# A change to a kernel

A Trainium2 kernel in raw Bass. Each change is traced through the code before it is run; then its result is given, and at the end why.

## The inputs

From the reference program:

~~~python
D_MODEL = 2048
BATCH = 1
SEQ = 256
DEPTH = 1
N_META = 16
CHUNK = 128
Q_BLOCK = 128
RET_HEADS = 8
RET_QK_DIM = 128
RET_V_DIM = 128
MLA_HEADS = 8
MLA_NOPE = 128
MLA_ROPE = 64
MLA_V = 128
MLA_Q_RANK = 512
MLA_KV_RANK = 256
D_MIX = RET_HEADS * RET_V_DIM + MLA_HEADS * MLA_V
IN_SIZES = (RET_HEADS * RET_QK_DIM, RET_HEADS * RET_QK_DIM, RET_HEADS * RET_V_DIM,
            RET_HEADS * RET_V_DIM, MLA_Q_RANK, MLA_KV_RANK, MLA_ROPE)
D_IN = sum(IN_SIZES)
D_FF = 5632
ROPE_THETA = 10000.0
EPS = 1e-6
kernel_name = "hymba_retnet_mla_macaron_sandwich"
_drawn_inputs = setup_inputs
def setup_inputs(seed: int = 0) -> dict:
    key = jax.random.key(seed)
    ks = jax.random.split(key, 24)
    L = DEPTH
    return {
        "x": jax.random.normal(ks[0], (BATCH, SEQ, D_MODEL), jnp.float32),
        "meta_tokens": jax.random.normal(ks[1], (N_META, D_MODEL), jnp.float32),
        "ffn1_pre_norm": _gain(ks[2], (L, D_MODEL)),
        "ffn1_w_gate": _normal(ks[3], (L, D_MODEL, D_FF), D_MODEL),
        "ffn1_w_up": _normal(ks[4], (L, D_MODEL, D_FF), D_MODEL),
        "ffn1_w_down": _normal(ks[5], (L, D_FF, D_MODEL), D_FF),
        "ffn1_post_norm": _gain(ks[6], (L, D_MODEL)),
        "mix_pre_norm": _gain(ks[7], (L, D_MODEL)),
        "w_in": _normal(ks[8], (L, D_MODEL, D_IN), D_MODEL),
        "ret_group_norm": _gain(ks[9], (L, RET_HEADS * RET_V_DIM)),
        "mla_q_norm": _gain(ks[10], (L, MLA_Q_RANK)),
        "mla_w_uq": _normal(ks[11], (L, MLA_Q_RANK, MLA_HEADS * (MLA_NOPE + MLA_ROPE)), MLA_Q_RANK),
        "mla_kv_norm": _gain(ks[12], (L, MLA_KV_RANK)),
        "mla_w_uk": _normal(ks[13], (L, MLA_KV_RANK, MLA_HEADS * MLA_NOPE), MLA_KV_RANK),
        "mla_w_uv": _normal(ks[14], (L, MLA_KV_RANK, MLA_HEADS * MLA_V), MLA_KV_RANK),
        "w_out": _normal(ks[15], (L, D_MIX, D_MODEL), D_MIX),
        "mix_post_norm": _gain(ks[16], (L, D_MODEL)),
        "ffn2_pre_norm": _gain(ks[17], (L, D_MODEL)),
        "ffn2_w_gate": _normal(ks[18], (L, D_MODEL, D_FF), D_MODEL),
        "ffn2_w_up": _normal(ks[19], (L, D_MODEL, D_FF), D_MODEL),
        "ffn2_w_down": _normal(ks[20], (L, D_FF, D_MODEL), D_FF),
        "ffn2_post_norm": _gain(ks[21], (L, D_MODEL)),
    }
def setup_inputs(seed=0):
    import zlib
    import numpy as np
    out = dict(_drawn_inputs(seed))
    spreads = {}
    factors = {'ffn1_pre_norm': 2.695,
     'ffn1_post_norm': 3.858,
     'ret_group_norm': 33.688,
     'mla_q_norm': 8.0,
     'mla_kv_norm': 8.0,
     'mix_post_norm': 11.242,
     'ffn2_pre_norm': 18.984,
     'ffn2_post_norm': 33.92}
    for name, (base, spread) in spreads.items():
        noise = np.random.default_rng([zlib.crc32(name.encode()), seed]).standard_normal(out[name].shape)
        drawn = base * np.exp(spread * noise) if base else spread * noise
        out[name] = __import__('jax').numpy.asarray(drawn.astype(out[name].dtype))
    for name, factor in factors.items():
        out[name] = (out[name] * factor).astype(out[name].dtype)
    return out
~~~

## The kernel

This version passes the check below. Parts that the changes do not touch are left out, as marked.

~~~python
from contextlib import ExitStack
import numpy as np
import concourse.bass as bass
from concourse import mybir
ACT = mybir.ActivationFunctionType
ALU = mybir.AluOpType
AX = mybir.AxisListType
F32 = mybir.dt.float32
F32R = mybir.dt.float32r
P = 128
DM, FF = 2048, 5632
REAL, META = 256, 16
TOK = REAL + META
KC = DM // P
HEADS, DH, ROPE = 8, 128, 64
Q_RANK, KV_RANK = 512, 256
QC, CC = Q_RANK // P, KV_RANK // P
EPS = 1e-6
MLA_SCALE = float(DH + ROPE) ** -0.5
PAIRS = HEADS // 2
# ... lines 21 to 24 left out
FFN_UNITS = 12 * SEGS
# ... lines 26 to 28 left out
U_FFN = (0, FFN_UNITS + PRE_UNITS + PAIRS * (PAIR_UNITS + OUT_UNITS))
U_PRE = FFN_UNITS
U_MIX = U_PRE + PRE_UNITS
U_ALL = U_FFN[1] + FFN_UNITS
C_RQ, C_RK, C_RV, C_RG = 0, 1024, 2048, 3072
C_CQ, C_CKV, C_KR = 4096, 4608, 4864
A_FFN = (0, 4 + 4 * SEGS + 4 + 4 * PAIRS)
A_MIX = 4 + 4 * SEGS
# ... lines 37 to 43 stand in the diff
GAINS = G_KV + CC
def pair_unit(p, j):
    if isinstance(p, int):
        return U_MIX + (j if p == 0 else PAIR_UNITS + 15 * (p - 1) + j)
    raise TypeError("give loops their own base")
def constants():
    pos = np.concatenate([META + np.arange(REAL), np.arange(META)]).astype(np.float32)
# ... lines 51 to 57 left out
    mask = np.zeros((2, P, TOK))
    mask[0, :, 0:P], mask[0, :, P:REAL] = tri, -1e30
    mask[1, :, P:REAL] = tri
    log_g = np.log(1.0 - 2.0 ** (-5.0 - np.arange(HEADS)))
# ... lines 62 to 65 left out
    dm = np.exp((META + n[None, :] - np.arange(META)[:, None])[None] * log_g[:, None, None]) * DH ** -0.5
    f = lambda a: np.ascontiguousarray(a, dtype=np.float32)
    return {
        "rope_ret": f(rope(DH)), "rope_mla": f(rope(ROPE)), "mask": f(mask),
        "decay": f(d.reshape(PAIRS, 2, P, 3 * P).transpose(0, 2, 1, 3)),
        "decay_meta": f(dm.reshape(PAIRS, 2, META, REAL).transpose(0, 2, 1, 3)),
        "ident": f(np.eye(P)),
    }
def build(nc, a, out):
    ctx = ExitStack()
    with ctx:
        def sb(name, shape, dt=F32):
            return ctx.enter_context(nc.sbuf_tensor(name, shape, dt))
        def sem(name):
            return ctx.enter_context(nc.semaphore(name))
# ... lines 81 to 89 left out
        tmp = sb("tmp", [P, 4, TOK])
        gains = sb("gains", [P, GAINS])
        ident = sb("ident_sb", [P, P])
        ones = sb("ones", [P, P])
        rope_ret = sb("rope_ret_sb", [P, 2, TOK])
        rope_mla = sb("rope_mla_sb", [P, 2, TOK])
        mask = sb("mask_sb", [P, 2, TOK])
        ssq = sb("ssq", [P, TOK])
# ... lines 98 to 104 stand in the diff
        cq_lo = sb("cq_lo", [P, QC, REAL], F32R)
        h = hT[:, :].rearrange("p (c n) -> p c n", c=KC)
        acc_t = acc[:, :].rearrange("p (c n) -> p c n", c=KC)
        sil, act = tmp[:, 0:2, :], tmp[:, 2:4, :]
        swap, prod, probs = tmp[:, 0, :], tmp[:, 1, :], tmp[:, 2:4, :]
# ... lines 110 to 123 left out
        MIX = TOK + 3 * REAL + 2 * 640 + 2 * 3 * P + 2 * REAL + 2 * TOK + QC * REAL
# ... lines 125 to 131 left out
        keep = carve(mix, 2 * TOK + QC * REAL, 2 * TOK + QC * REAL)[:, 0, :]
# ... lines 133 to 138 left out
        x_sb = acc[:, 0:2 * DM].rearrange("p (t d) -> p t d", t=2)
        meta_sb = mix[0:META, 0:DM]
        gain_rows = mix[0:GAINS, DM:DM + P]
        bank = [ctx.enter_context(nc.psum_tensor(f"bank{i}", [P, 512], F32)) for i in range(8)]
        spill = nc.dram_tensor("h_spill", (P, KC * TOK), F32).ap()
        gains_in = sem("gains_in")
        consts_in = sem("consts_in")
        tables_in = sem("tables_in")
# ... lines 147 to 150 left out
        unit_used = sem("unit_used")
        ones_set = sem("ones_set")
        gains_tr = sem("gains_tr")
        gains_ready = sem("gains_ready")
        x_tr = sem("x_tr")
        h_ready = sem("h_ready")
        post_scaled = sem("post_scaled")
        tile_done = sem("tile_done")
        tile_added = sem("tile_added")
        squared = sem("squared")
        pool_step = sem("pool_step")
# ... lines 162 to 168 stand in the diff
        up_scaled = sem("up_scaled")
        gate_scaled = sem("gate_scaled")
        silu_done = sem("silu_done")
# ... lines 172 to 223 left out
        def split_parts(u0, kind):
            if kind == "kr":
                src = slot(raw, u0, k=KC, n=KC * ROPE)
                hi, lo = (slot(r, u0, k=KC).rearrange("p k (r n) -> p k r n", r=2) for r in (w_hi, w_lo))
                return [(src, hi[:, :, r, :], lo[:, :, r, :]) for r in range(2)]
            if kind == "uq":
                src = slot(raw, u0, k=QC, n=QC * 384).rearrange("p k (h n) -> p k h n", h=2)
                hi, lo = (slot(r, u0, k=QC, n=QC * 384) for r in (w_hi, w_lo))
                cut = [(slice(0, DH), slice(0, 2 * DH)), (slice(DH, DH + ROPE), slice(2 * DH, 384))]
                return [(src[:, :, :, a_], *(x[:, :, b_].rearrange("p k (h n) -> p k h n", h=2) for x in (hi, lo)))
                        for a_, b_ in cut]
            n = CC * 256 if kind == "ukv" else UNIT
            return [tuple(x[:, u0 % SLOTS, 0:n] for x in (raw, w_hi, w_lo))]
        def pair_kind(j):
            return {8: "uq", 9: "ukv", 10: "ukv"}.get(j, "full")
        kt = {name: a[name].rearrange("(k p) n -> p k n", p=P) for name in
              ("ffn1_w_gate", "ffn1_w_up", "ffn1_w_down", "ffn2_w_gate", "ffn2_w_up",
               "ffn2_w_down", "w_in", "mla_w_uq", "mla_w_uk", "mla_w_uv", "w_out")}
        FILL = 32
        block = ctx.enter_context(nc.Block())
        @block.sync
        def _(sp):
            def load(u, u0, halves):
                if not (isinstance(u, int) and u < SLOTS):
                    sp.wait_ge(lo_ready, u - SLOTS + 1)
                for d, s in halves:
                    sp.dma_start(d, s).then_inc(raw_full[u0 % SLOTS], 16)
            def gate_up(u, u0, w, col, kh):
                v = slot(raw, u0, k=8)
                load(u, u0, [(v[:, 4 * i:4 * i + 4, :],
                              kt[w][:, 8 * kh + 4 * i:8 * kh + 4 * i + 4, bass.ds(col, 256)])
                             for i in range(2)])
            def down(u, u0, w, k0, k1, q):
                v = slot(raw, u0, k=4)
                load(u, u0, [(v[:, 2 * i:2 * i + 2, :], kt[w][:, bass.ds(k, 2), q * 512:q * 512 + 512])
                             for i, k in enumerate((k0, k1))])
            def ffn_loads(f, between=None):
                g, up, dn = (f"ffn{f + 1}_w_{x}" for x in ("gate", "up", "down"))
                U = U_FFN[f]
# ... lines 263 to 269 stand in the diff
                with sp.Fori(0, SEGS - 1) as i:
                    u0 = U + 8
                    u = sp.snap(i * 12 + u0)
                    col0 = sp.snap(i * SEG + SEG)
                    col1 = sp.snap(i * SEG + SEG + 256)
                    k0 = sp.snap(i * 4)
                    k1 = sp.snap(i * 4 + 2)
                    half(u, u0, col0)
                    for q in range(4):
                        down(u + 4 + q, u0 + 4 + q, dn, k0, k1, q)
                    half(u + 8, u0 + 8, col1)
                for q in range(4):
                    u = U + FFN_UNITS - 4 + q
                    down(u, u, dn, 4 * SEGS - 4, 4 * SEGS - 2, q)
            def pair_loads(u, u0, c256, c384, p2):
                for b, c in enumerate((C_RK, C_RQ, C_RV, C_RG)):
                    for kh in range(2):
                        gate_up(u + 2 * b + kh, u0 + 2 * b + kh, "w_in", c256[c], kh)
                v = slot(raw, u0 + 8, k=QC, n=QC * 384)
# ... lines 289 to 291 left out
                for j, w in enumerate(("mla_w_uk", "mla_w_uv")):
                    v = slot(raw, u0 + 9 + j, k=CC, n=CC * 256)
# ... lines 294 to 296 left out
                if not isinstance(p2, int):
                    sp.wait_ge(ret_masked, p2)
            sp.dma_start(meta_sb, a["meta_tokens"]).then_inc(x_in[0], 16)
            def x_loads(pieces):
# ... lines 301 to 308 stand in the diff
            v = slot(raw, u, k=KC, n=KC * ROPE)
            load(u, u, [(v[:, 8 * i:8 * i + 8, :], kt["w_in"][:, 8 * i:8 * i + 8, C_KR:C_KR + ROPE])
                        for i in range(2)])
            for b in range(2):
                for kh in range(2):
                    u = U_PRE + 3 + 2 * b + kh
                    gate_up(u, u, "w_in", C_CQ + 256 * b, kh)
            sp.wait_ge(h_ready, 2 * KC)
            sp.dma_start(spill, hT[:, :]).then_inc(spilled, 16)
            def decay_load(src_p):
                sp.dma_start(decay, a["decay"][src_p]).then_inc(decay_in, 16)
                sp.dma_start(decay_meta[0:META], a["decay_meta"][src_p]).then_inc(decay_in, 16)
            cols = {c: c for c in (0, C_RK, C_RV, C_RG)}
            pair_loads(U_MIX, U_MIX, cols, 0, 0)
            sp.wait_ge(lat_normed, 2)
            decay_load(0)
            with sp.Fori(0, PAIRS - 1) as i:
                u0 = U_MIX + PAIR_UNITS
                u = sp.snap(i * 15 + u0)
                cols = {c: sp.snap(i * 256 + (256 + c)) for c in (0, C_RK, C_RV, C_RG)}
                c384 = sp.snap(i * 384 + 384)
                p2 = sp.snap(i * 2 + 2)
                k0 = sp.snap(i * 2)
                k1 = sp.snap(i * 2 + HEADS)
                d0 = sp.snap(i * (P * 6 * P) + P * 6 * P)
                dm0 = sp.snap(i * (META * 2 * REAL) + META * 2 * REAL)
                pair_loads(u, u0, cols, c384, p2)
                dsrc = a["decay"].rearrange("a p h n -> (a p h n)")[bass.ds(d0, P * 6 * P)]
                sp.dma_start(decay, dsrc.rearrange("(p h n) -> p h n", p=P, h=2)).then_inc(decay_in, 16)
                msrc = a["decay_meta"].rearrange("a p h n -> (a p h n)")[bass.ds(dm0, META * 2 * REAL)]
                sp.dma_start(decay_meta[0:META], msrc.rearrange("(p h n) -> p h n", p=META, h=2)).then_inc(decay_in, 16)
# ... lines 340 to 344 left out
            sp.wait_ge(spilled, 16)
            sp.wait_ge(mix_ready, 4 * PAIRS)
            sp.dma_start(hT[:, :], spill).then_inc(reloaded, 16)
            ffn_loads(1)
            for b in range(4):
                for t in range(2):
                    sp.wait_ge(out_ready, 2 * b + t + 1)
                    sp.dma_start(out[t * P:(t + 1) * P, b * 512:(b + 1) * 512],
                                 raw[:, t, b * 512:(b + 1) * 512]).then_inc(stored, 16)
            sp.wait_ge(stored, 16 * 8)
        @block.gpsimd
        def _(pool):
            steps = [0]
            nc.gpsimd.memset(ones[:, :], 1.0).then_inc(ones_set, 1)
            nc.gpsimd.memset(eps, EPS).then_inc(ones_set, 1)
            nc.gpsimd.memset(ckv_hi[:, :, TOK:].bitcast(F32), 0.0).then_inc(pad_zero, 1)
            nc.gpsimd.memset(ckv_lo[:, :, TOK:].bitcast(F32), 0.0).then_inc(pad_zero, 1)
            def accumulate(src, c, last):
                if c == 0:
                    return
                n = src(c).shape[-1]
                so_far = src(0) if c == 1 else ssq[:, 0:n]
                if c > 1:
                    pool.wait_ge(pool_step, steps[0])
                add = nc.gpsimd.tensor_tensor(ssq[:, 0:n], so_far, src(c), ALU.add)
                if c == last:
                    add.then_inc(ssq_ready, 1)
                else:
                    add.then_inc(pool_step, 1)
                    steps[0] += 1
            def sum_output(norm, sq0, n):
                pool.wait_ge(ms_done, norm)
                for c in range(12):
                    pool.wait_ge(squared, sq0 + c + 1)
                    accumulate(lambda k: tmp[:, k % 4, 0:n], c, 11)
            def sum_residual(norm, sq0, n):
                if norm:
                    pool.wait_ge(ms_done, norm)
                for c in range(KC):
                    pool.wait_ge(squared, sq0 + c + 1)
                    accumulate(lambda k: acc_t[:, k, 0:n], c, KC - 1)
            def add_to_residual(stage, n):
                for c in range(KC):
                    pool.wait_ge(post_scaled, KC * stage + c + 1)
                    nc.gpsimd.tensor_tensor(h[:, c, 0:n], h[:, c, 0:n], acc_t[:, c, 0:n], ALU.add).then_inc(h_ready, 1)
            sum_residual(0, 0, TOK)
            sum_output(1, 16, TOK)
            add_to_residual(0, TOK)
            sum_residual(2, 32, TOK)
# ... lines 394 to 400 left out
        def _(act_e):
            def copy(o, i):
                return nc.scalar.activation(o, i, ACT.Copy)
            def split(u, u0, kind="full", filled=0):
                act_e.wait_ge(raw_full[u0 % SLOTS], filled + FILL * (u0 // SLOTS + 1))
                if not (isinstance(u, int) and u < SLOTS):
                    act_e.wait_ge(unit_used, u - SLOTS + 1)
                for src, hi, _ in split_parts(u0, kind):
                    last = copy(hi, src)
# ... lines 410 to 417 stand in the diff
                nc.scalar.activation(hn_hi[:, c, 0:n], h[:, c, 0:n], ACT.Copy, scale=gains[:, g:g + 1]).then_inc(hn_hi_done, 1)
            def square_residual(c, n):
                nc.scalar.activation(acc_t[:, c, 0:n], h[:, c, 0:n], ACT.Square).then_inc(squared, 1)
            def residual_operand(stage, n):
                for c in range(KC):
                    operand_hi(stage, c, n)
                    square_residual(c, n)
            def square_output(stage, q, n):
                for i in range(4):
                    c = 4 * q + i
                    if q < 3 or i == 3:
                        act_e.wait_ge(acc_ready, A_DONE[stage] + q + 1)
                    else:
                        act_e.wait_ge(tile_added, 3 * stage + i + 1)
                    if c == KC - 1:
                        act_e.wait_ge(ssq_ready, 2 * stage + 2)
                    elif q > 0:
                        act_e.wait_ge(pool_step, POOL_OUT[stage] + max(c - 4, 1))
                    nc.scalar.activation(tmp[:, i, 0:n], acc_t[:, c, 0:n], ACT.Square).then_inc(squared, 1)
            def ffn(f, n, tail):
                U = U_FFN[f]
# ... lines 439 to 447 left out
                for j in range(2 - f, 8):
                    split(U + j + 2, U + j + 2)
# ... lines 450 to 457 left out
                with act_e.Fori(0, SEGS - 1) as i:
                    u0 = U + 8
# ... lines 460 to 462 left out
                    for j in range(12):
                        split(u + (j + 2), u0 + j + 2, filled=filled)
# ... lines 465 to 471 left out
                        if j == 11:
                            act_hi(c0 + 2, 1)
# ... lines 474 to 479 stand in the diff
                        square_output(stage, q - 1, n)
                square_output(stage, 3, n)
                if stage < 2:
                    tail(u + 4)
            def swap_halves(index, src, n, width):
# ... lines 485 to 487 left out
                for b in range(P // width):
                    o = b ^ 1
                    last = copy(swap[b * width:(b + 1) * width, 0:n], src[o * width:(o + 1) * width, 0:n])
                last.then_inc(swapped, 1)
            def pair_projections(j, u, r0, h0, first):
# ... lines 493 to 508 left out
                if j == 9:
                    for c in range(2):
                        copy(mla_k[:, c, :], bank[(3, 0)[c]][:, 0:TOK]).then_inc(mk_ready, 1)
                    for c in range(2):
# ... lines 513 to 515 left out
                        copy(ret_v[0:META, c, REAL:], b[0:META, REAL:3 * P]).then_inc(v_ready, 1)
            def attention(j, h0, m0):
# ... lines 518 to 522 left out
                if j == 2:
                    exps(h0)
                    for c in range(2):
                        act_e.wait_ge(ret_ms, h0 + c + 1)
                        nc.scalar.activation(ret_rs[:, c, :], bank[4 + 2 * c][:, 0:REAL], ACT.Sqrt, bias=eps, scale=1.0 / DH).then_inc(ret_std, 1)
# ... lines 528 to 539 left out
            def exps(hd):
                for t in range(2):
                    act_e.wait_ge(neg_max, hd * 2 + (t + 1))
                    nc.scalar.activation(probs[:, t, :], probs[:, t, :], ACT.Exp, bias=small[:, 4 + t:5 + t],
                                         accum_out=small[:, 6 + t:7 + t]).then_inc(exp_done, 1)
            def probs_copy(hd):
                act_e.wait_ge(probs_tr, hd + 1)
                copy(sc[:, 0, 0:3 * P], bank[5][:, 0:3 * P])
                copy(sc[0:META, 0, 3 * P:640], bank[7][0:META, 0:REAL]).then_inc(probsT_ready, 1)
            def mix_hi_ret(h0, m0, c):
                act_e.wait_ge(ret_f, h0 + c + 1)
                copy(dn_hi[:, c, 0:REAL], ret_o[:, c, :]).then_inc(mix_hi_done, 1)
            def mix_hi_mla(hd, c):
# ... lines 553 to 568 stand in the diff
                if c == 0:
                    act_e.wait_ge(gains_ready, 1)
                operand_hi(0, c, TOK)
            split(3, 3)
# ... lines 573 to 576 left out
            def tail1(u):
                split(u + 2, u + 2, kind="kr" if u + 2 == U_PRE + 2 else "full")
# ... lines 579 to 585 left out
            def latent_std(index, rank, n):
                act_e.wait_ge(lat_ms, index + 1)
                nc.scalar.activation(rstd[:, 0:n], bank[7][:, 0:n], ACT.Sqrt, bias=eps, scale=1.0 / rank).then_inc(lat_std, 1)
            def latent_hi(before, tiles, n, f, dst):
                for c in range(tiles):
                    act_e.wait_ge(lat_normed, before + c + 1)
                    copy(dst[:, c, 0:n], f[:, c, 0:n]).then_inc(lat_hi_done, 1)
            for j in range(1, PRE_UNITS):
                u = U_PRE + j
# ... lines 595 to 634 left out
            def tail2(u):
                if u + 2 <= last:
                    split(u + 2, u + 2)
# ... lines 638 to 644 left out
        def _(pe):
            mm = nc.tensor.matmul
            def mm3(o, w, wl, x, xl, first, last):
                mm(o, w, x, start=first, stop=False)
                mm(o, w, xl, start=False, stop=False)
                return mm(o, wl, x, start=False, stop=last)
            def first_unit(u, u0, kh, banks, n, fine, after=None):
# ... lines 652 to 654 left out
                for k in range(8):
                    kk = 8 * kh + k
                    pe.wait_ge(hn_ready, fine + kk + 1)
                    for c in range(2):
                        cs = slice(c * P, (c + 1) * P)
                        last = mm3(bank[banks[c]][:, 0:n], wh[:, k, cs], wl[:, k, cs],
                                   hn_hi[:, kk, 0:n], hn_lo[:, kk, 0:n], kk == 0, kk == KC - 1)
                    if k == 7:
# ... lines 663 to 673 stand in the diff
                        last = mm3(bank[banks[c]][:, 0:n], wh[:, k, cs], wl[:, k, cs],
                                   hn_hi[:, kk, 0:n], hn_lo[:, kk, 0:n], kk == 0, kk == KC - 1)
                last.then_inc(unit_used, 1)
            def down_unit(u, u0, q, n, tiles=False, second=None):
# ... lines 678 to 684 left out
                for i, ks in parts:
# ... lines 686 to 690 left out
                        cs = slice(i * P, (i + 1) * P)
                        last = mm3(o, wh[:, k, cs], wl[:, k, cs], dn_hi[:, k, 0:n], dn_lo[:, k, 0:n],
                                   k == 0, k == 3)
# ... lines 694 to 707 stand in the diff
                A = A_FFN[f] + 4
                for j in range(8):
                    banks = ((0, 1), (2, 3), (4, 5), (6, 7))[j // 2]
                    if j < 2:
                        first_unit(U + j, U + j, j, banks, n, 2 * KC * f, after if f == 0 else None)
                        continue
                    if j == 2 and f == 0:
                        pe.wait_ge(gains_in, 16 * 8)
                        pe.wait_ge(h_ready, KC)
                        nc.tensor.transpose(bank[7][:, 0:GAINS], gain_rows, ident[0:GAINS, 0:GAINS]).then_inc(gains_tr, 1)
                    if j == 5:
                        if f == 0:
# ... lines 720 to 727 stand in the diff
                    c0 = pe.snap(i * 4 + (ch + 4))
                    a0 = pe.snap(i * 4 + A)
                    for j in range(4):
# ... lines 731 to 735 left out
                        proj_unit(u + j, u0 + j, j % 2, ((0, 1), (2, 3))[j // 2], n)
# ... lines 737 to 748 left out
                    for j in range(4):
                        if j == 0:
                            pe.wait_ge(acc_ready, a0 + 3)
                        proj_unit(u + (8 + j), u0 + 8 + j, j % 2, ((4, 5), (6, 7))[j // 2], n)
# ... lines 753 to 760 left out
            def pair_projections(j, u, u0, r0, h0, p0):
# ... lines 762 to 769 left out
                if j == 8:
                    pe.wait_ge(lo_ready, u + 9)
                    pe.wait_ge(vT_ready, h0 + 2)
                    pe.wait_ge(lat_ready, CC + QC)
# ... lines 774 to 803 left out
                if j == 10:
# ... lines 805 to 807 left out
                    for r in range(3):
# ... lines 809 to 815 left out
                        ts = slice(r * P, (r + 1) * P)
# ... lines 817 to 824 left out
            def attention(g, h0, r0, p1):
                if g == 0:
                    pe.wait_ge(rotated, r0 + 4)
                    pe.wait_ge(v_ready, h0 + 2)
                    for c in range(2):
# ... lines 830 to 833 left out
                        mm(m[0:META, 0:REAL], k[:, REAL:TOK], q, start=True, stop=True).then_inc(ret_scores, 1)
# ... lines 835 to 840 left out
                if g == 2:
                    for c in range(2):
                        pe.wait_ge(ret_sq_done, h0 + c + 1)
                        mm(bank[4 + 2 * c][:, 0:REAL], ones[:, :], ret_sq[:, c, :], start=True, stop=True).then_inc(ret_ms, 1)
# ... lines 845 to 854 left out
            def mla_s(h0, c, r0, p1):
                pe.wait_ge(mk_ready, h0 + 2)
                pe.wait_ge(rotated, r0 + 5)
                rows = slice(64 * c, 64 * c + 64)
                for t in range(2):
                    ts = slice(t * P, (t + 1) * P)
                    b = bank[(5, 7)[t]][:, 0:TOK]
                    mm(b, mla_q[:, c, ts], mla_k[:, c, :], start=True, stop=False)
                    mm(b, mla_qr[rows, ts], mla_kr[rows, :], start=False, stop=True).then_inc(mla_scores, 1)
            def mla_t(hd):
# ... lines 865 to 867 left out
                tr(bank[5][:, P:REAL], probs[:, 1, 0:P], ident[:, :])
                tr(bank[5][:, REAL:3 * P], probs[:, 1, P:REAL], ident[:, :])
                tr(bank[7][0:META, 0:P], probs[:, 0, REAL:TOK], ident[:, :])
                tr(bank[7][0:META, P:REAL], probs[:, 1, REAL:TOK], ident[:, :]).then_inc(probs_tr, 1)
            def mla_o(h0, c):
# ... lines 873 to 875 left out
                values(bank[4 + 2 * c], (mla_v[:, 0, cs], mla_v[:, 1, cs]), mla_v[0:META, 2, cs],
                       sc[:, 0, :]).then_inc(mla_out, 1)
            pe.wait_ge(consts_in, 32)
            nc.tensor.transpose(bank[0][:, 0:KC], gain_rows[0:KC, :], ident[0:KC, 0:KC]).then_inc(gains_tr, 1)
            def transpose_x(c):
# ... lines 881 to 883 left out
                if c >= X_AHEAD:
                    pe.wait_ge(h_ready, c - X_AHEAD + 1)
                cs = slice(c * P, (c + 1) * P)
                for t in range(2):
                    nc.tensor.transpose(b[:, t * P:(t + 1) * P], x_sb[:, t, cs], ident[:, :])
                nc.tensor.transpose(b[:, REAL:TOK], meta_sb[:, cs], ident[0:META, 0:META]).then_inc(x_tr, 1)
            for c in range(X_AHEAD):
                transpose_x(c)
            pe.wait_ge(gains_ready, 1)
# ... lines 893 to 898 stand in the diff
            pe.wait_ge(lo_ready, u + 1)
            wh, wl = slot(w_hi, u, k=KC), slot(w_lo, u, k=KC)
            for k in range(KC):
                last = mm3(bank[2][:, 0:TOK], wh[:, k, :], wl[:, k, :], hn_hi[:, k, :], hn_lo[:, k, :],
                           k == 0, k == KC - 1)
            last.then_inc(unit_used, 1)
# ... lines 905 to 911 stand in the diff
                    last = mm(bank[7][:, 0:n], ones[:, :], lat_sq[:, c, 0:n], start=(c == 0), stop=(c == tiles - 1))
                last.then_inc(lat_ms, 1)
            for j in range(PAIR_UNITS):
# ... lines 915 to 921 stand in the diff
                    pe.wait_ge(lat_read, CC + 2)
                if j == 3:
                    pe.wait_ge(lat_std, 1)
                    latent_sum(CC, QC, REAL)
# ... lines 926 to 960 left out
            for g in range(7):
                attention(g, HEADS - 2, 1 + 5 * (PAIRS - 1), PAIRS)
            pe.wait_ge(mix_ready, 4 * PAIRS)
            for q in range(4):
                if q > 1:
                    pe.wait_ge(acc_ready, a0 + q - 1)
# ... lines 967 to 975 stand in the diff
                    pe.wait_ge(h_ready, 3 * KC + c + 1)
                    for t in range(2):
                        tr = nc.tensor.transpose(bank[4 * t + b][:, i * P:(i + 1) * P], h[:, c, t * P:(t + 1) * P], ident[:, :])
                        if i == 3:
                            tr.then_inc(out_tr, 1)
        @block.vector
        def _(dve):
            tt, stt, ts = nc.vector.tensor_tensor, nc.vector.scalar_tensor_tensor, nc.vector.tensor_scalar
            class Own:
                n, turn, per = 0, None, 0
                def wait(self):
                    dve.wait_ge(dve_step, self.n if self.turn is None else self.turn * self.per + self.n)
                def step(self, ins):
                    ins.then_inc(dve_step, 1)
                    self.n += 1
            own = Own()
            def split(u, u0, kind="full"):
                dve.wait_ge(hi_ready, u + 1)
                for src, hi, lo in split_parts(u0, kind):
                    last = tt(lo, src, hi.bitcast(F32), ALU.subtract)
                last.then_inc(lo_ready, 1)
            def add_group(u, q, ready, n):
# ... lines 998 to 1000 left out
                for i in range(4):
                    c = 4 * q + i
                    b = bank[(4 if q % 2 == 0 else 0) + i][:, 0:n]
                    last = tt(acc_t[:, c, 0:n], acc_t[:, c, 0:n], b, ALU.add)
                last.then_inc(acc_ready, 1)
            def last_units(stage, u, tail):
                n = (TOK, REAL, REAL)[stage]
                for q in range(3):
                    tail(u + q)
                    add_group(u + q, q, A_DONE[stage] + q - 3, n)
                tail(u + 3)
                dve.wait_ge(acc_ready, A_DONE[stage])
                for i in range(4):
                    if i < 3:
                        dve.wait_ge(tile_done, 3 * stage + i + 1)
                    else:
                        dve.wait_ge(unit_used, u + 4)
                    t = acc_t[:, 12 + i, 0:n]
# ... lines 1019 to 1045 stand in the diff
                U = U_FFN[f]
                ch = 44 * f
                A = A_FFN[f] + 4
                def gate_scale(u, c0, first_bank):
                    dve.wait_ge(unit_used, u + 1)
                    for c in range(2):
                        if not (isinstance(c0, int) and c0 + c < 2):
                            dve.wait_ge(act_done, c0 + c - 1)
                        tt(sil[:, c, 0:n], bank[first_bank + c][:, 0:n], r_pre[:, 0:n], ALU.mult).then_inc(gate_scaled, 1)
                def up_times(u, c0, first_bank):
                    dve.wait_ge(unit_used, u + 1)
                    for c in range(2):
                        if not (isinstance(c0, int) and c0 + c < 2):
                            dve.wait_ge(act_ready, c0 + c - 1)
                        tt(act[:, c, 0:n], bank[first_bank + c][:, 0:n], r_pre[:, 0:n], ALU.mult).then_inc(up_scaled, 1)
                    for c in range(2):
                        dve.wait_ge(silu_done, c0 + c + 1)
                        dve.wait_ge(up_scaled, c0 + c + 1)
                        tt(act[:, c, 0:n], sil[:, c, 0:n], act[:, c, 0:n], ALU.mult).then_inc(act_done, 1)
                def act_lo(c0, half):
                    for c in range(2):
                        dve.wait_ge(act_hi_done, c0 + c + 1)
                        k = 2 * half + c
                        tt(dn_lo[:, k, 0:n], act[:, c, 0:n], dn_hi[:, k, 0:n].bitcast(F32), ALU.subtract).then_inc(act_ready, 1)
# ... lines 1070 to 1102 left out
            def rotate(index, src, n, table, dst, factor=None):
# ... lines 1104 to 1106 left out
                own.wait()
                last = tt(dst, prod[:, 0:n], swap[:, 0:n], ALU.add)
                if factor is not None:
                    own.step(last)
                    own.wait()
# ... lines 1112 to 1114 left out
            def pair_projections(j, u, r0, h0, p0):
# ... lines 1116 to 1121 left out
                if j == 5:
                    dve.wait_ge(unit_used, u + 6)
                    for c in range(2):
                        tt(ret_vT[:, c, :], bank[c][:, 0:TOK], r_pre[:, :], ALU.mult).then_inc(vT_ready, 1)
                if j == 7:
                    dve.wait_ge(unit_used, u + 8)
                    for c in range(2):
                        tt(ret_gate[:, c, :], bank[2 + c][:, 0:REAL], r_pre[:, 0:REAL], ALU.mult).then_inc(rg_scaled, 1)
                if j == 8:
                    rotate(r0 + 4, bank[2], REAL, rope_mla, mla_qr)
                if j == 10:
# ... lines 1133 to 1135 left out
                    nc.vector.tensor_copy(mla_v[0:META, 2, :], bank[3][0:META, 0:REAL]).then_inc(mv_ready, 1)
            def attention(j, h0, p0):
                if j == 0:
                    dve.wait_ge(decay_in, p0 * 32 + 32)
                    for c in range(2):
                        dve.wait_ge(ret_scores, h0 + c + 1)
                        tt(sc[:, c, 0:3 * P], bank[4 + 2 * c][:, 0:3 * P], decay[:, c, :], ALU.mult)
                        tt(sc[0:META, c, 3 * P:640], bank[5 + 2 * c][0:META, 0:REAL], decay_meta[0:META, c, :], ALU.mult).then_inc(ret_masked, 1)
# ... lines 1144 to 1155 left out
            def softmax(hd):
                for t in range(2):
                    b = bank[(5, 7)[t]][:, 0:TOK]
                    dve.wait_ge(mla_scores, hd * 2 + (t + 1))
                    own.step(stt(out=probs[:, t, :], in0=b, scalar=MLA_SCALE, in1=mask[:, t, :], op0=ALU.mult, op1=ALU.add))
                    own.wait()
                    own.step(nc.vector.reduce_max(small[:, 2 + t:3 + t], probs[:, t, :], AX.X))
                    own.wait()
                    ts(small[:, 4 + t:5 + t], small[:, 2 + t:3 + t], -1.0, None, ALU.mult).then_inc(neg_max, 1)
                for t in range(2):
                    dve.wait_ge(exp_done, hd * 2 + (t + 1))
                    own.step(nc.vector.reciprocal(small[:, 10 + t:11 + t], small[:, 6 + t:7 + t]))
                    own.wait()
                    ts(probs[:, t, :], probs[:, t, :], small[:, 10 + t:11 + t], None, ALU.mult).then_inc(probs_ready, 1)
            def group_norm(h0, p0, c):
                dve.wait_ge(ret_std, h0 + c + 1)
                dve.wait_ge(gate_ready, h0 + c + 1)
                own.step(nc.vector.reciprocal(ret_rs[:, c, :], ret_rs[:, c, :]))
                own.wait()
                own.step(tt(ret_o[:, c, :], ret_o[:, c, :], ret_rs[:, c, :], ALU.mult))
                own.wait()
                stt(out=ret_o[:, c, :], in0=ret_o[:, c, :], scalar=small[:, 8 + c:9 + c], in1=ret_gate[:, c, :],
                    op0=ALU.mult, op1=ALU.mult).then_inc(ret_f, 1)
                dve.wait_ge(mix_hi_done, p0 * 4 + (c + 1))
                tt(dn_lo[:, c, 0:REAL], ret_o[:, c, :], dn_hi[:, c, 0:REAL].bitcast(F32), ALU.subtract).then_inc(mix_ready, 1)
# ... lines 1181 to 1192 stand in the diff
                    nc.vector.tensor_copy(h[:, c, :], bank[2 + c % X_AHEAD][:, 0:TOK]).then_inc(h_ready, 1)
                if c >= 2:
                    operand_lo(0, c - 2, TOK)
            split(3, 3)
            dve.wait_ge(gains_tr, 2)
            ts(gains[:, G_POST[0]:G_POST[0] + KC], bank[7][:, G_POST[0]:G_POST[0] + KC], 0.5, None, ALU.mult)
            ts(gains[:, G_POST[2]:G_POST[2] + KC], bank[7][:, G_POST[2]:G_POST[2] + KC], 0.5, None, ALU.mult)
            nc.vector.tensor_copy(gains[:, G_PRE[1]:G_POST[2]], bank[7][:, G_PRE[1]:G_POST[2]])
            nc.vector.tensor_copy(gains[:, G_RET:GAINS], bank[7][:, G_RET:GAINS]).then_inc(gains_ready, 1)
            def tail1(u):
                split(u + 2, u + 2, kind="kr" if u + 2 == U_PRE + 2 else "full")
# ... lines 1204 to 1206 left out
            dve.wait_ge(tables_in, 48)
            def latent_read(u, before, tiles, n, banks, f):
                dve.wait_ge(unit_used, u + 1)
                for c in range(tiles):
                    tt(f[:, before + c, 0:n], bank[banks[c]][:, 0:n], r_pre[:, 0:n], ALU.mult).then_inc(lat_read, 1)
            def latent_norm(index, before, tiles, n, f, gain, hi, lo):
                dve.wait_ge(lat_std, index + 1)
                own.step(nc.vector.reciprocal(rstd[:, 0:n], rstd[:, 0:n]))
                own.wait()
                for c in range(tiles):
                    stt(out=f[:, c, 0:n], in0=f[:, c, 0:n], scalar=gains[:, gain + c:gain + c + 1],
                        in1=rstd[:, 0:n], op0=ALU.mult, op1=ALU.mult).then_inc(lat_normed, 1)
                for c in range(tiles):
                    dve.wait_ge(lat_hi_done, before + c + 1)
                    tt(lo[:, c, 0:n], f[:, c, 0:n], hi[:, c, 0:n].bitcast(F32), ALU.subtract).then_inc(lat_ready, 1)
# ... lines 1222 to 1233 left out
            own.wait()
# ... lines 1235 to 1295 left out
~~~

## The check

Each version is built for the chip and then run in the instruction-level simulator with its race detector on. The run must end, and the outputs must be finite and agree with the reference within bounds. A version can fail by a data race, a semaphore race, a deadlock, NaN or inf, wrong values, a read of memory that it has not written, or a refusal by the build. The simulator fills memory that was never written with NaN and refuses most reads of bytes that still belong to an earlier tile.

## Change 1, to the kernel above

~~~diff
--- before.py
+++ after.py
@@ -37,7 +37,7 @@
 A_DONE = tuple(a + 4 + 4 * (n - 1) for a, n in ((A_FFN[0], SEGS), (A_MIX, PAIRS), (A_FFN[1], SEGS)))
 POOL_OUT = (14, 38, 62)
 X_AHEAD = 6
-UNIT_AT_CHUNK = (0, 6, 12)
+UNIT_AT_CHUNK = (3, 8, 13)
 G_PRE, G_POST = (0, 2 * KC, 4 * KC), (KC, 3 * KC, 5 * KC)
 G_RET = 6 * KC
 G_Q, G_KV = G_RET + HEADS, G_RET + HEADS + QC
@@ -98,7 +98,7 @@
         rstd = sb("rstd", [P, TOK])
         r_pre = sb("r_pre", [P, TOK])
         small = sb("small", [P, 16])
-        eps = small[:, 0:1]
+        eps, root = small[:, 0:1], small[:, 12:15]
         ckv_hi = sb("ckv_hi", [P, CC, 3 * P], F32R)
         ckv_lo = sb("ckv_lo", [P, CC, 3 * P], F32R)
         cq_hi = sb("cq_hi", [P, QC, REAL], F32R)
@@ -162,7 +162,9 @@
         ssq_ready = sem("ssq_ready")
         ms_done = sem("ms_done")
         std_done = sem("std_done")
-        rstd_done = sem("rstd_done")
+        diag_done = sem("diag_done")
+        spread = sem("spread")
+        r_kept = sem("r_kept")
         dve_step = sem("dve_step")
         hn_hi_done = sem("hn_hi_done")
         hn_ready = sem("hn_ready")
@@ -263,7 +265,7 @@
                 def half(u, u0, col, between=None):
                     for j, (w, kh) in enumerate(((g, 0), (g, 1), (up, 0), (up, 1))):
                         gate_up(u + j, u0 + j, w, col, kh)
-                        if between is not None and j < 2:
+                        if between is not None and j < 3:
                             between(j)
                 half(U, U, 0, between)
                 half(U + 4, U + 4, 256)
@@ -301,8 +303,20 @@
                 for i in pieces:
                     cs = slice(i * 512, (i + 1) * 512)
                     sp.dma_start(x_sb[:, :, cs], a["x"].rearrange("(t p) d -> p t d", p=P)[:, :, cs]).then_inc(x_in[i], 16)
+            def beside_first_units(j):
+                if j < 2:
+                    x_loads(((1, 2), (3,))[j])
+                    return
+                for name, at0, rows in (("ffn1_post_norm", G_POST[0], KC), ("mix_pre_norm", G_PRE[1], KC),
+                                        ("mix_post_norm", G_POST[1], KC), ("ffn2_pre_norm", G_PRE[2], KC),
+                                        ("ffn2_post_norm", G_POST[2], KC), ("ret_group_norm", G_RET, HEADS),
+                                        ("mla_q_norm", G_Q, QC), ("mla_kv_norm", G_KV, CC)):
+                    sp.dma_start(gain_rows[at0:at0 + rows, :],
+                                 a[name].rearrange("o (c p) -> (o c) p", p=P)).then_inc(gains_in, 16)
+                for t, name in ((rope_ret, "rope_ret"), (rope_mla, "rope_mla"), (mask, "mask")):
+                    sp.dma_start(t[:, :, :], a[name].rearrange("t p n -> p t n")).then_inc(tables_in, 16)
             x_loads((0,))
-            ffn_loads(0, between=lambda j: x_loads(((1, 2), (3,))[j]))
+            ffn_loads(0, between=beside_first_units)
             for kh in range(2):
                 gate_up(U_PRE + kh, U_PRE + kh, "w_in", C_CKV, kh)
             u = U_PRE + 2
@@ -410,8 +424,10 @@
                 last.then_inc(hi_ready, 1)
             def std(norm, n):
                 act_e.wait_ge(ms_done, norm + 1)
-                dst = rstd if norm % 2 else r_pre
-                nc.scalar.activation(dst[:, 0:n], bank[7][:, 0:n], ACT.Sqrt, bias=eps, scale=1.0 / DM).then_inc(std_done, 1)
+                last = nc.scalar.activation(root[:, 0:2], bank[7][:, 0:2], ACT.Sqrt, bias=eps, scale=1.0 / DM)
+                if n == TOK:
+                    last = nc.scalar.activation(root[0:META, 2:3], bank[7][0:META, 2:3], ACT.Sqrt, bias=small[0:META, 0:1], scale=1.0 / DM)
+                last.then_inc(std_done, 1)
             def operand_hi(stage, c, n):
                 act_e.wait_ge(h_ready, stage * KC + c + 1)
                 g = G_PRE[stage] + c
@@ -474,6 +490,7 @@
                 last_units(2 * f, U + FFN_UNITS - 4, tail)
             def last_units(stage, u, tail):
                 n = (TOK, REAL, REAL)[stage]
+                nc.scalar.activation(small[:, 15:16], eps, ACT.Sqrt)
                 for q in range(4):
                     tail(u + q)
                     if q > 0:
@@ -553,16 +570,7 @@
                 act_e.wait_ge(mla_out, hd + 1)
                 copy(dn_hi[:, 2 + c, 0:REAL], bank[4 + 2 * c][:, 0:REAL]).then_inc(mix_hi_done, 1)
             act_e.dma_start(ident[:, :], a["ident"]).then_inc(consts_in, 16)
-            for name, at0, rows in (("ffn1_pre_norm", G_PRE[0], KC), ("ffn1_post_norm", G_POST[0], KC),
-                                    ("mix_pre_norm", G_PRE[1], KC), ("mix_post_norm", G_POST[1], KC),
-                                    ("ffn2_pre_norm", G_PRE[2], KC), ("ffn2_post_norm", G_POST[2], KC),
-                                    ("ret_group_norm", G_RET, HEADS), ("mla_q_norm", G_Q, QC),
-                                    ("mla_kv_norm", G_KV, CC)):
-                act_e.dma_start(gain_rows[at0:at0 + rows, :], a[name].rearrange("o (c p) -> (o c) p", p=P)
-                                ).then_inc(consts_in if at0 == 0 else gains_in, 16)
-            act_e.dma_start(rope_ret[:, :, :], a["rope_ret"].rearrange("t p n -> p t n")).then_inc(tables_in, 16)
-            act_e.dma_start(rope_mla[:, :, :], a["rope_mla"].rearrange("t p n -> p t n")).then_inc(tables_in, 16)
-            act_e.dma_start(mask[:, :, :], a["mask"].rearrange("t p n -> p t n")).then_inc(tables_in, 16)
+            act_e.dma_start(gain_rows[0:KC, :], a["ffn1_pre_norm"].rearrange("o (c p) -> (o c) p", p=P)).then_inc(consts_in, 16)
             for c in range(KC):
                 if c in UNIT_AT_CHUNK:
                     split(UNIT_AT_CHUNK.index(c), UNIT_AT_CHUNK.index(c))
@@ -663,11 +671,13 @@
                         last.then_inc(unit_used, 1)
                     if after is not None:
                         after(kk)
-            def proj_unit(u, u0, kh, banks, n):
+            def proj_unit(u, u0, kh, banks, n, between=None):
                 pe.wait_ge(lo_ready, u + 1)
                 wh, wl = slot(w_hi, u0, k=8), slot(w_lo, u0, k=8)
                 last = None
                 for c in range(2):
+                    if c == 1 and between is not None:
+                        between()
                     for k in range(8):
                         kk = 8 * kh + k
                         cs = slice(c * P, (c + 1) * P)
@@ -694,14 +704,25 @@
                     if tiles and i < 3:
                         last.then_inc(tile_done, 1)
                 last.then_inc(unit_used, 1)
+            def token_tiles(n):
+                return [(0, P), (P, REAL), (REAL, TOK)][:3 if n == TOK else 2]
             def feature_sum(norm, n):
                 pe.wait_ge(ssq_ready, norm + 1)
-                last = mm(bank[7][:, 0:n], ones[:, :], ssq[:, 0:n], start=True, stop=norm % 2 == 0)
-                if norm % 2:
-                    for i in range(4):
-                        pe.wait_ge(squared, KC * norm + 12 + i + 1)
-                        last = mm(bank[7][:, 0:n], ones[:, :], tmp[:, i, 0:n], start=False, stop=i == 3)
+                terms = 5 if norm % 2 else 1
+                for k in range(terms):
+                    if k > 0:
+                        pe.wait_ge(squared, KC * norm + 12 + k)
+                    src = ssq if k == 0 else tmp[:, k - 1, :]
+                    for t, (t0, t1) in enumerate(token_tiles(n)):
+                        last = mm(bank[7][0:t1 - t0, t:t + 1], src[:, t0:t1], ones[:, 0:1], start=k == t == 0,
+                                  stop=k == terms - 1, skip_group_check=True)
                 last.then_inc(ms_done, 1)
+            def spread_factor(norm, n):
+                pe.wait_ge(diag_done, norm + 1)
+                for t0, t1 in token_tiles(n):
+                    last = mm(bank[7][:, t0:t1], ones[0:t1 - t0, :], rstd[0:t1 - t0, t0:t1], start=t0 == 0,
+                              stop=True, skip_group_check=True)
+                last.then_inc(spread, 1)
             def ffn(f, n, after=None):
                 U = U_FFN[f]
                 ch = 44 * f
@@ -720,8 +741,9 @@
                             pe.wait_ge(gains_ready, 2)
                         feature_sum(4 * f, n)
                     if j == 6:
-                        pe.wait_ge(std_done, 4 * f + 1)
-                    proj_unit(U + j, U + j, j % 2, banks, n)
+                        pe.wait_ge(r_kept, 2 * f + 1)
+                    proj_unit(U + j, U + j, j % 2, banks, n,
+                              between=(lambda: spread_factor(4 * f, n)) if j == 5 else None)
                 with pe.Fori(0, SEGS - 1) as i:
                     u0 = U + 8
                     u = pe.snap(i * 12 + u0)
@@ -893,6 +915,7 @@
             pe.wait_ge(ones_set, 2)
             ffn(0, TOK, after=lambda kk: transpose_x(kk + X_AHEAD) if kk + X_AHEAD < KC else None)
             feature_sum(1, TOK)
+            spread_factor(1, TOK)
             for j in range(2):
                 first_unit(U_PRE + j, U_PRE + j, j, (0, 1), TOK, KC)
             u = U_PRE + 2
@@ -905,7 +928,8 @@
             for j in range(4):
                 if j == 2:
                     feature_sum(2, TOK)
-                proj_unit(U_PRE + 3 + j, U_PRE + 3 + j, j % 2, ((3, 4), (5, 6))[j // 2], REAL)
+                proj_unit(U_PRE + 3 + j, U_PRE + 3 + j, j % 2, ((3, 4), (5, 6))[j // 2], REAL,
+                          between=(lambda: spread_factor(2, TOK)) if j == 2 else None)
             def latent_sum(before, tiles, n):
                 for c in range(tiles):
                     pe.wait_ge(lat_sqd, before + c + 1)
@@ -915,7 +939,7 @@
                 if j == 0:
                     pe.wait_ge(lat_read, CC)
                 if j == 1:
-                    pe.wait_ge(std_done, 3)
+                    pe.wait_ge(r_kept, 2)
                     latent_sum(0, CC, TOK)
                 if j == 2:
                     pe.wait_ge(rotated, 1)
@@ -967,9 +991,10 @@
                 u = U_FFN[1] - 4 + q
                 down_unit(u, u, q, REAL, tiles=q == 3)
             feature_sum(3, REAL)
+            spread_factor(3, REAL)
             ffn(1, REAL)
             feature_sum(5, REAL)
-            pe.wait_ge(rstd_done, 6)
+            spread_factor(5, REAL)
             for b in range(4):
                 for i in range(4):
                     c = 4 * b + i
@@ -1019,27 +1044,37 @@
                     tt(t, t, bank[i][:, 0:n], ALU.add).then_inc(tile_added if i < 3 else acc_ready, 1)
                 if stage < 2:
                     tail(u + 4)
-            def invert(norm, t, n):
+            def token_factor(norm, n):
                 dve.wait_ge(std_done, norm + 1)
-                nc.vector.reciprocal(t[:, 0:n], t[:, 0:n]).then_inc(rstd_done, 1)
-                dve.wait_ge(rstd_done, norm + 1)
+                own.step(nc.vector.reciprocal(root[:, 0:2], root[:, 0:2]))
+                if n == TOK:
+                    own.step(nc.vector.reciprocal(root[0:META, 2:3], root[0:META, 2:3]))
+                own.wait()
+                for t in range(2):
+                    last = ts(rstd[:, t * P:(t + 1) * P], ident[:, :], root[:, t:t + 1], None, ALU.mult)
+                if n == TOK:
+                    last = ts(rstd[0:META, REAL:TOK], ident[0:META, 0:META], root[0:META, 2:3], None, ALU.mult)
+                last.then_inc(diag_done, 1)
+                dve.wait_ge(spread, norm + 1)
             def operand_lo(stage, c, n):
                 dve.wait_ge(hn_hi_done, stage * KC + c + 1)
                 g = G_PRE[stage] + c
                 stt(out=hn_lo[:, c, 0:n], in0=h[:, c, 0:n], scalar=gains[:, g:g + 1], in1=hn_hi[:, c, 0:n].bitcast(F32),
                     op0=ALU.mult, op1=ALU.subtract).then_inc(hn_ready, 1)
             def post_norm(stage, n):
-                invert(2 * stage + 1, rstd, n)
+                token_factor(2 * stage + 1, n)
                 LAG = 3
                 for c in range(KC + LAG):
                     if c < KC:
                         g = G_POST[stage] + c
                         stt(out=acc_t[:, c, 0:n], in0=acc_t[:, c, 0:n], scalar=gains[:, g:g + 1],
-                            in1=rstd[:, 0:n], op0=ALU.mult, op1=ALU.mult).then_inc(post_scaled, 1)
+                            in1=bank[7][:, 0:n], op0=ALU.mult, op1=ALU.mult).then_inc(post_scaled, 1)
                     if c >= LAG and stage < 2:
                         operand_lo(stage + 1, c - LAG, n)
             def pre_norm(norm, n):
-                invert(norm, r_pre, n)
+                token_factor(norm, n)
+                nc.vector.tensor_copy(r_pre[:, 0:n], bank[7][:, 0:n]).then_inc(r_kept, 1)
+                dve.wait_ge(r_kept, norm // 2 + 1)
                 for q in range(4):
                     nc.vector.memset(acc_t[:, 4 * q:4 * q + 4, :], 0.0).then_inc(acc_ready, 1)
             def ffn(f, n, tail):
@@ -1181,12 +1216,11 @@
             def mla_lo(h0, p0, c):
                 dve.wait_ge(mix_hi_done, p0 * 4 + (c + 3))
                 tt(dn_lo[:, 2 + c, 0:REAL], bank[4 + 2 * c][:, 0:REAL], dn_hi[:, 2 + c, 0:REAL].bitcast(F32), ALU.subtract).then_inc(mix_ready, 1)
-            split(0, 0)
             dve.wait_ge(gains_tr, 1)
             nc.vector.tensor_copy(gains[:, 0:KC], bank[0][:, 0:KC]).then_inc(gains_ready, 1)
             dve.wait_ge(gains_ready, 1)
             for c in range(KC + 2):
-                if c in UNIT_AT_CHUNK[1:]:
+                if c in UNIT_AT_CHUNK:
                     split(UNIT_AT_CHUNK.index(c), UNIT_AT_CHUNK.index(c))
                 if c < KC:
                     dve.wait_ge(x_tr, c + 1)
~~~

### Trace

1. Hunks in order.
 - `UNIT_AT_CHUNK` becomes (3, 8, 13).
 - `root` = `small[:, 12:15]`, F32, 3 columns.
 - `rstd_done` goes; `diag_done`, `spread`, `r_kept` arrive.
 - SP: `between` runs for j = 0, 1, 2; `beside_first_units` takes over 8 gain DMAs (`gains_in`) and 3 table DMAs (`tables_in`).
 - ACT: `std` writes `root` from `bank[7]` columns 0 to 2; a Sqrt into `small[:, 15:16]` is added; the start-up DMAs shrink to two.
 - PE: `proj_unit` gets `between`; `feature_sum` puts one column per token tile; `spread_factor` writes `bank[7][:, 0:n]` from `ones` and `rstd`; waits move to `r_kept`; the final `pe.wait_ge(rstd_done, 6)` becomes `spread_factor(5, REAL)`.
 - DVE: `token_factor` builds diagonals in `rstd`; `post_norm` reads `bank[7]` as `in1`; `pre_norm` copies `bank[7]` to `r_pre`; `split(0, 0)` moves into the chunk loop.

2. Start-up order. Can split(0) at chunk 3 lock DVE? ACT reaches it after `operand_hi` 0 to 2, which need `h_ready` 3, made by DVE at c = 0..2. PE's first six transposes need no `h_ready`. At c = 8, DVE needs ACT past `operand_hi` 7, so `h_ready` 8, so `x_tr` 8. Transpose 7 follows kk = 1, needing `hn_ready` 2, given at DVE c = 3. At c = 13, `h_ready` 13 is needed; transpose 12 follows kk = 6, needing `hn_ready` 7 from c = 8. Transpose 14 follows kk = 8 in unit 1, whose lo half comes from c = 8. The last trips have no split. No cycle here.

3. Moved DMAs. `consts_in` gets ident and the first gain: 2 × 16 = 32, matching `pe.wait_ge(consts_in, 32)`. `gains_in` gets 8 × 16 = 128, matching `16 * 8`; tables give 48, matching `dve.wait_ge(tables_in, 48)`. They are issued after unit 2's load, while PE asks for `gains_in` only at j == 2. DVE's new reads of `ident` follow `gains_tr`, which PE raises after its `consts_in` wait. The counts agree.

4. `feature_sum` in the bank. `start=k == t == 0` is true only for k = 0, t = 0. That matmul writes 128 partitions, column 0, and per the Trainium skill's PSUM page clears the bits of the whole bank in all four quadrants. Columns 1 and 2 then overwrite at k = 0 and accumulate for k = 1..4. For t = 2 the output is `bank[7][0:16, 2:3]`, which ACT reads with `root[0:META, 2:3]`: only written bytes. `start` leads correctly to sums of 2048 squares.

5. `spread_factor`. Output [128, 128], [128, 128] and, for TOK, [128, 16] from K = 16. Each column of `rstd` holds one nonzero, the tile's `root`, so each output row is the per-token factor. `rstd[0:128, 0:256]` and `rstd[0:16, 256:272]` are written in full by `token_factor` before `diag_done`. Overwriting columns 0..2 follows ACT's read through `std_done` and DVE. PSUM is DVE's only PSUM tensor input in the new stt, with `acc_t` in SBUF: legal.

6. Counts. `diag_done` and `spread` rise once per norm 0..5. `r_kept` rises for norms 0, 2, 4 to 1, 2, 3; PE waits for 2f + 1 = 1 and 3, and for 2 before latent sums. These fit. Does latent `rstd` collide with the diagonals? `lat_ms` follows PE's own spread read, since matmuls complete in order, so ACT's write of `rstd` is ordered.

7. Could the mid-unit spread hang? At j == 5 it needs ACT's `std` and DVE's `pre_norm` before unit 5 finishes. Formerly PE waited only at j == 6. Where ACT and DVE call these is in left-out lines 450 to 457 and 1070 to 1102, so nothing is concluded there.

8. New long-lived reads of `bank[7]`. Formerly `rstd` in SBUF fed `post_norm`; now `in1=bank[7][:, 0:n]` is read for c = 0..15. Which PE write comes next in bank 7?
 - After norm 1: units use banks 0 to 4, then `feature_sum(2)` waits `ssq_ready` 3. That needs every square, hence every `h_ready` of stage 0, hence Pool past `post_scaled` 16. All reads precede.
 - After norm 3: `ffn(1)` uses banks 0 to 5 up to `feature_sum(4)`, gated by `ssq_ready` 5 in the same way. Ordered.
 - After norm 5: the output transposes write `bank[4 * t + b]`.

9. Output transposes by hand. c = 0: banks 0 and 4, wait `h_ready` 49. c = 5: b = 1, banks 1 and 5. c = 12: b = 3, i = 0; t = 0 writes bank 3, t = 1 writes `bank[7][:, 0:128]`. The gate is `pe.wait_ge(h_ready, 3 * KC + c + 1)` = 61. `h_ready` counts 16 copies, then 16 per stage, so 61 means Pool's stage-2 add of chunk 12 is done. Pool waited `post_scaled` ≥ 32 + 13 = 45, so DVE has scaled chunks 0..12 only.

10. Does anything order DVE's stt for chunks 13, 14 and 15 before that transpose? Each still reads `bank[7][:, 0:256]`, covering the columns being written. PE's preceding waits are `diag_done` 6, raised before any of these reads, and the `h_ready` values. The hunk prints the loop heads and joins the `h_ready` line directly, so no further wait stands between. In the old code bank 7 was no longer read after `std_done`, which `rstd_done` 6 covered; that protection does not reach the new reads. c = 13 writes columns 128..255 with reads 14 and 15 unordered; c = 14 writes columns 256..383 of the same bank beside read 15. Only c = 15 is after all reads.

11. Consequence. It is a write after read on the same PSUM bytes, and TensorE writing with VectorE reading one bank and quadrant, which the Trainium skill's PSUM page names a collision needing a semaphore by bank. If the write won, chunk 13's scaling would take transposed data instead of the factor. Pool may be slower than DVE and hide it in time, but no semaphore states that order.

12. Weighing. The start-up, sums, spread and counts close; the placement in step 7 is not visible. The fault of steps 9 and 10 stands on printed lines and is unordered on every schedule. The forecast is a race report on bank 7 in the final transposes at b = 3.

Verdict before the run: it fails with a data race (chance of passing: 9 in 100).

### Result

The version failed with a data race.

~~~text
PsumBankConflict: PSUM bank conflict (core 0): PE WRITE(bank7) and the earlier DVE READ(bank7) both use PSUM bank 7, partitions 0-31, and nothing orders them: the earlier instruction is DVE instruction #1514 and engine PE is only synchronized with DVE instructions through #1511.
Prior Instruction I-7965 : DVE TensorScalarPtr out=[dt.float32@acc_set+4080:[[4352, 128], [1, 256]]] in=[dt.float32@acc_set+4080:[[4352, 128], [1, 256]], dt.float32@gains_set+95:[[110, 128], [1, 1]], dt.float32@bank7_set:[[512, 128], [1, 256]]] op0=AluOpType.mult reverse0=False op1=AluOpType.mult reverse1=False apply_transpose=False is_tensor_scalar_addr=False is_scalar_tensor_tensor=True is_tensor_tensor_scan=False negate_second_output=False  update:S[post_scaled]++1
Current Instruction I-6710 :  PE Matmult out=[dt.float32@bank7_set:[[512, 128], [1, 128]]] in=[dt.float32@ident_sb_set:[[128, 128], [1, 128]], dt.float32@hT_set+3392:[[4352, 128], [1, 128]]] start_tensor_calc=True stop_tensor_calc=True is_transpose=True tile_size=(128, 128) tile_position=(0, 0) 
~~~

## Trying a fix

Steps 9 and 10 found it. `hT_set+3392` is chunk 12, t = 1; `acc_set+4080` is chunk 15, DVE #1514; PE is synchronized through #1511, chunk 12. Before its first bank 7 transpose, PE must wait for all 48 `post_scaled` increments. Other printed reuses of bank 7 are ordered.

~~~diff
--- before.py
+++ after.py
@@ -999,4 +999,6 @@
                 for i in range(4):
                     c = 4 * b + i
+                    if c == 12:
+                        pe.wait_ge(post_scaled, 3 * KC)
                     pe.wait_ge(h_ready, 3 * KC + c + 1)
                     for t in range(2):
~~~

At c = 12 the wait for 48 covers all three stages of 16 scalings, so every stage-2 read of `bank[7]` precedes the first transpose into it. After `spread` 6, the scaling loop waits on nothing from PE, so no cycle arises, and 48 is the final count. The report came at the last norm, so little remains unseen; a fault in the output copies or wrong values from the new sums could still show. Chance of passing: 91 in 100.

The patched version passed the check.

The run confirms that, with the wait for 48 `post_scaled` increments, the version passes; the patched version was not run on a chip. The patch cures the fault. It gives up the overlap of the last scalings with chunk 12's transposes, including the t = 0 one into bank 3, which a wait placed at t = 1 would keep. Another place to mend is `post_norm`, by copying the factor to SBUF first. No run tested the other hunks alone.

## Why change 1 failed

The deciding rule, from the message and the Trainium skill's PSUM page, is order per bank and quadrant, not per chunk. On a chip an overlap raises PSUM_COLLISION, and an early write also destroys the factor. Whether Pool's pace hides it there was not run. Before the change the factor sat in SBUF `rstd`, and `rstd_done` 6 implied that bank 7 had been read.

The trace in hindsight. The forecast was right. Step 9 with step 10 decided it, and both hold. Step 7 rested on left-out lines; the failing run reached the final transposes and the patched version passed with the same mid-unit spread, so that doubt about a hang is settled for the simulator. The start-up order of step 2 and the earlier bank 7 reuse of step 8 are settled likewise.

To carry over. When a value once held in SBUF is instead read from a PSUM bank over many chunks, find the next writer of that bank and check that its wait covers the last read, not just the chunk being written.
